# A change to a kernel

A Trainium2 kernel in raw Bass. Each change is traced through the code before it is run; then its result is given, and at the end why.

## The inputs

From the reference program:

~~~python
D_MODEL = 1024
BATCH = 1
SEQ = 256
DEPTH = 2
HEAD_DIM = 64
N_HEADS_GDN = 6
N_HEADS_DSW = 6
N_HEADS_SB = 4
D_GDN = N_HEADS_GDN * HEAD_DIM
D_DSW = N_HEADS_DSW * HEAD_DIM
D_SB = N_HEADS_SB * HEAD_DIM
D_MIX = D_GDN + D_DSW + D_SB
CONV_WIDTH = 4
GDN_CHUNK = 64
DSW_CONFIGS = ((128, 1), (512, 4), (2048, 16))
SB_BLOCK = 128
D_FF = 2816
N_EXPERTS = 8
TOP_K = 2
MOE_D_FF = 3584
PLE_DIM = 256
N_DENSE = (DEPTH + 1) // 2
N_MOE = DEPTH // 2
RMS_EPS = 1e-6
IN_SPLITS = (D_GDN,) * 4 + (N_HEADS_GDN,) * 2 + (D_DSW,) * 3 + (D_SB,) * 3
D_IN = 4 * D_GDN + 2 * N_HEADS_GDN + 3 * D_DSW + 3 * D_SB
kernel_name = 'hybrid_gdn_dilated_stickbreaking_moe'
F32 = jnp.float32
_drawn_inputs = setup_inputs
def setup_inputs(seed: int = 0) -> dict:
    key = jax.random.key(seed)
    ks = jax.random.split(key, 24)
    def nrm(k, shape, scale):
        return scale * jax.random.normal(k, shape, F32)
    dt = jnp.exp(jax.random.uniform(ks[6], (DEPTH, N_HEADS_GDN), F32, math.log(1e-3), math.log(1e-1)))
    return {
        'x': nrm(ks[0], (BATCH, SEQ, D_MODEL), 1.0),
        'p': nrm(ks[1], (DEPTH, BATCH, SEQ, PLE_DIM), 1.0),
        'attn_norm_w': 1.0 + nrm(ks[2], (DEPTH, D_MODEL), 0.02),
        'w_in': nrm(ks[3], (DEPTH, D_MODEL, D_IN), D_MODEL ** -0.5),
        'conv_w': nrm(ks[4], (DEPTH, CONV_WIDTH, 3 * D_GDN), CONV_WIDTH ** -0.5),
        'a_log': jnp.log(jax.random.uniform(ks[5], (DEPTH, N_HEADS_GDN), F32, 1.0, 16.0)),
        'dt_bias': dt + jnp.log(-jnp.expm1(-dt)),
        'gdn_norm_w': 1.0 + nrm(ks[7], (DEPTH, HEAD_DIM), 0.02),
        'dsw_norm_w': 1.0 + nrm(ks[8], (DEPTH, HEAD_DIM), 0.02),
        'sb_norm_w': 1.0 + nrm(ks[9], (DEPTH, HEAD_DIM), 0.02),
        'w_out': nrm(ks[10], (DEPTH, D_MIX, D_MODEL), D_MIX ** -0.5),
        'ffn_norm_w': 1.0 + nrm(ks[11], (DEPTH, D_MODEL), 0.02),
        'ffn_w1': nrm(ks[12], (N_DENSE, D_MODEL, D_FF), D_MODEL ** -0.5),
        'ffn_w3': nrm(ks[13], (N_DENSE, D_MODEL, D_FF), D_MODEL ** -0.5),
        'ffn_w2': nrm(ks[14], (N_DENSE, D_FF, D_MODEL), D_FF ** -0.5),
        'router_w': nrm(ks[15], (N_MOE, D_MODEL, N_EXPERTS), D_MODEL ** -0.5),
        'moe_w1': nrm(ks[16], (N_MOE, N_EXPERTS, D_MODEL, MOE_D_FF), D_MODEL ** -0.5),
        'moe_w3': nrm(ks[17], (N_MOE, N_EXPERTS, D_MODEL, MOE_D_FF), D_MODEL ** -0.5),
        'moe_w2': nrm(ks[18], (N_MOE, N_EXPERTS, MOE_D_FF, D_MODEL), MOE_D_FF ** -0.5),
        'ple_proj': nrm(ks[19], (DEPTH, PLE_DIM, D_MODEL), PLE_DIM ** -0.5),
        'ple_norm_w': 1.0 + nrm(ks[20], (DEPTH, D_MODEL), 0.02),
        'ple_gate': nrm(ks[21], (DEPTH, D_MODEL, D_MODEL), D_MODEL ** -0.5),
        'final_norm_w': 1.0 + nrm(ks[22], (D_MODEL,), 0.02),
    }
def setup_inputs(seed=0):
    import zlib
    import numpy as np
    out = dict(_drawn_inputs(seed))
    spreads = {}
    factors = {'gdn_norm_w': 18.714,
     'dsw_norm_w': 8.245,
     'sb_norm_w': 9.881,
     'ple_norm_w': 200.0,
     'final_norm_w': 22.621,
     'ffn_norm_w': 4.719}
    for name, (base, spread) in spreads.items():
        noise = np.random.default_rng([zlib.crc32(name.encode()), seed]).standard_normal(out[name].shape)
        drawn = base * np.exp(spread * noise) if base else spread * noise
        out[name] = jnp.asarray(drawn.astype(out[name].dtype))
    for name, factor in factors.items():
        out[name] = (out[name] * factor).astype(out[name].dtype)
    return out
~~~

## The kernel

This version passes the check below. Parts that the changes do not touch are left out, as marked.

~~~python
from contextlib import ExitStack
import numpy as np
import concourse.bass as bass
from concourse import mybir
ALU = mybir.AluOpType
ACT = mybir.ActivationFunctionType
F32 = mybir.dt.float32
F32R = mybir.dt.float32r
I32 = mybir.dt.int32
AX_X = mybir.AxisListType.X
P = 128
T, D = 256, 1024
NB = T // P
KC = D // P
# ... lines 15 to 63 left out
        before = self.last.get(bank)
# ... lines 65 to 80 left out
EARLY, LATE = (0, 1), (2, 3)
# ... lines 82 to 88 left out
def mixer_tiles(t, L):
# ... lines 90 to 93 left out
    turn_tiles(t, 3 * L, [(c, (4, 5, 6, 7)[c]) for c in EARLY + LATE] if L == 0 else [(c, c) for c in LATE])
# ... lines 95 to 145 left out
    for m in range(2):
        for b in range(NB):
            t.add(("WO", L, b, m), 4 + 2 * m + b, "v")
        for c in (EARLY, LATE)[m]:
            t.add(("T", 3 * L + 1, c), c, "av")
def ple_tiles(t, L):
    for m in range(2):
        for b in range(NB):
            t.add(("PP", L, b, m), 2 * m + b, "")
        turn_tiles(t, 3 * L + 2, [(c, 4 + c) for c in (EARLY, LATE)[m]])
# ... lines 156 to 212 left out
            tile["before"], tile["back"] = t.last[tile["bank"]], 1
# ... lines 214 to 228 left out
    for L in range(DEPTH):
# ... lines 230 to 264 left out
    before, signals = len(order), early[0]
# ... lines 266 to 273 left out
    after = order[before:]
    turns = order[:before]
    return dict(before=[key for key in turns if key[0] != "SCRATCH"], turns=turns, each=each, after=after, last=last,
                until=until, turn=turn,
                per_signal=per_signal)
# ... lines 279 to 332 left out
def build(nc, x, stream, experts, columns, rows, final_w, consts, out):
# ... lines 334 to 336 left out
    in_round, after = plan["turns"] + plan["each"], plan["turns"] + plan["after"]
# ... lines 338 to 342 left out
    with ExitStack() as ctx:
        def sb(name, shape, dt=F32):
            return ctx.enter_context(nc.sbuf_tensor(name, shape, dt))
        def sem(name):
            return ctx.enter_context(nc.semaphore(name))
        ps = ctx.enter_context(nc.psum_tensor("ps", [P, 8, 512], F32))
# ... lines 349 to 358 left out
        hn = sb("hn", [P, NB, D])
# ... lines 360 to 380 left out
        sizes = dict(xc=CQ * (T + 3) + 1, qkv=CQ * T, att=CA * T, z=NB * DG, dva=NB * HW * (HD + 1), sva=NB * DS,
                     dec=1536, mt=1536, xt=1536, xi=1536, ab=24, em=30, lnp=12, beta=12, g=12, gc=18, xa=12,
# ... lines 383 to 388 left out
        work = sb("work", [P, off])
# ... lines 390 to 398 left out
        rrow = hn[:, 0, 0:T]
# ... lines 400 to 407 left out
        pbuf = area("xc", 0, 1536)
        coupling, small_t, small, outer = (area("xc", 256 * i, 256) for i in range(4))
        vt = area("xc", 1536, NB * DG).rearrange("p (b c) -> p b c", b=NB)
        dec, mt, xt, xi = area("dec"), area("mt"), area("xt"), area("xi")
# ... lines 412 to 417 left out
        o = hn
# ... lines 419 to 434 left out
        osq = (attn[:, KC * T + 768:KC * T + 1536], area("dec", 0, NB * DG), attn[:, KC * T + 1536:KC * T + 2048])
# ... lines 436 to 480 left out
        xg = hn[:, 0, :]
        nil = part(place["mt"][0], D)
        row_gate = part(R0 + 200 + 256, NB * TOPK)
        f0 = place["dec"][0]
# ... lines 485 to 488 left out
        s_cst, s_blank = sem("constants_landed"), sem("zero_square_ready")
# ... lines 490 to 496 left out
        s_vstep, s_astep, s_pstep = sem("vector_step"), sem("scalar_step"), sem("gpsimd_step")
# ... lines 498 to 531 left out
        def bank(key, start=0, width=512):
            return ps[:, tiles.at[key]["bank"], start:start + width]
# ... lines 534 to 668 left out
        def _(pool):
# ... lines 670 to 710 left out
            def mixers(L):
# ... lines 712 to 727 left out
                for g in range(GS):
                    pool.wait_ge(s_dexp, GS * L + g + 1)
                    d = dec[:, GW * g:GW * g + GW].rearrange("p (s i) -> p s i", s=3)
# ... lines 731 to 799 left out
            pool.dma_start(x_rows.rearrange("(b p) c -> p b c", p=P), hn[:, :, :]).then_inc(s_xrow, 16)
# ... lines 801 to 823 left out
        def _(act):
            st = Count(s_astep)
            split = Split(split_upper)
            def squares_of(occ, m, items=None):
                for b in range(NB):
                    residual_ready(act, occ, b, m, items)
                    nc.scalar.activation(hn[:, b, 512 * m:512 * m + 512], h[:, b, 512 * m:512 * m + 512], ACT.Square,
                                         accum_out=area("rs", 64 + 2 * m + b, 1)).then_inc(s_sumsq, 1)
            def turned_residual(occ, which, items=None):
                if occ == 0:
                    act.wait_ge(s_cols, 16)
                for c in which:
                    key = ("T", occ, c)
                    filled(act, key, items)
                    for k in (2 * c, 2 * c + 1):
                        ins = nc.scalar.activation(xh[:, T * k:T * k + T], bank(key, T * (k % 2), T), ACT.Copy,
                                                   scale=col(COL_NORM(occ) + k))
                    ins.then_inc(s_free["a"], 1)
# ... lines 842 to 858 left out
            def mixers(L):
                if L == 0:
                    turned_residual(0, EARLY)
                    split.behind(("T", 0, 3), most=1)
                    turned_residual(0, LATE)
# ... lines 864 to 866 left out
                else:
                    squares_of(3, 1)
                    turned_residual(3, LATE)
# ... lines 870 to 896 left out
                for g in range(GS):
                    drained(act, ("R", L, g), "v")
                    d = dec[:, GW * g:GW * g + GW]
# ... lines 900 to 956 left out
                for lev in range(SMALL, NLEV):
                    for g in range(GS):
# ... lines 959 to 962 left out
                        nc.scalar.copy(pbuf[:, at], bank(("P", L, lev, g), 0, GW)).then_inc(s_free["a"], 1)
# ... lines 964 to 1002 left out
                turned_residual(3 * L + 1, EARLY)
                squares_of(3 * L + 1, 1)
                turned_residual(3 * L + 1, LATE)
                if L == 0:
                    split.behind(("WO", L, 1, 1))
            def ple(L, items=None):
                occ = 3 * L + 2
                squares_of(occ, 0, items)
                turned_residual(occ, EARLY, items)
                squares_of(occ, 1, items)
                turned_residual(occ, LATE, items)
                split.behind(("PP", L, 1, 1), items)
                act.wait_ge(s_rstd, occ + 1)
                for m in range(2):
# ... lines 1017 to 1023 left out
                    if m == 0:
                        split.behind(key, items)
                        squares_of(occ + 1, 0)
                        if L == 0:
                            turned_residual(3, EARLY)
# ... lines 1029 to 1043 left out
            for b in range(NB):
                nc.scalar.activation(hn[:, b, :], h[:, b, :], ACT.Copy, scale=area("rstd", b, 1)).then_inc(s_hn, 1)
# ... lines 1046 to 1116 left out
        def _(dve):
# ... lines 1118 to 1125 left out
            def turned_residual(occ, which, items=None):
                for c in which:
                    key = ("T", occ, c)
                    drained(dve, key, "a", items)
                    for k in (2 * c, 2 * c + 1):
                        ins = nc.vector.scalar_tensor_tensor(out=xl[:, T * k:T * k + T], in0=bank(key, T * (k % 2), T),
                                                             scalar=col(COL_NORM(occ) + k),
                                                             in1=xh[:, T * k:T * k + T].bitcast(F32), op0=ALU.mult,
                                                             op1=ALU.subtract)
                    ins.then_inc(s_free["v"], 1)
# ... lines 1136 to 1167 left out
            def decays(L):
# ... lines 1169 to 1176 left out
                for g in range(GS):
                    filled(dve, ("R", L, g))
                    for k, b, at in group_heads(g):
                        ins = nc.vector.tensor_scalar(dec[:, system_at(k, b)],
# ... lines 1181 to 1213 left out
            def keys_with_keys(L):
# ... lines 1215 to 1217 left out
                for g in range(GS):
                    filled(dve, ("KK", L, g))
                    dve.wait_ge(s_dec, GS * L + g + 1)
                    for k, b, at in group_heads(g):
                        ins = nc.vector.scalar_tensor_tensor(out=mt[:, system_at(k, b)], in0=bank(("KK", L, g), at, P),
                                                             scalar=area("beta", b * HG + k, 1),
                                                             in1=dec[:, system_at(k, b)], op0=ALU.mult, op1=ALU.mult)
                    ins.then_inc(s_free["v"], 1)
            def queries_with_keys(L):
                for g in range(GS):
                    filled(dve, ("QK", L, g))
                    drained(dve, ("KK", L, g), "v")
                    d = dec[:, GW * g:GW * g + GW]
# ... lines 1231 to 1380 left out
                    vb = heads(v[:, b, :], count)
                    ins = nc.vector.tensor_tensor(vb, vb, per_head(area("rs", start + b * count, count), count), ALU.mult)
                    if n == 1:
                        if b:
                            ins.then_inc(s_o, 1)
                    else:
                        ins.then_inc(st.sem, st.up())
                if n != 1:
                    step()
                    v = v.rearrange("p b (h e) -> p b h e", h=count)
                    nc.vector.tensor_tensor(v, v, head_weight(L, 1 if n == 0 else 2), ALU.mult).then_inc(s_o, 1)
            def turned_output(L, c):
                first, count, _ = OUT_TILES[c]
                drained(dve, ("OT", L, c), "a")
                at = slice(T * first, T * first + T * count)
                nc.vector.tensor_tensor(xl[:, at], bank(("OT", L, c), 0, T * count), xh[:, at].bitcast(F32),
                                        ALU.subtract).then_inc(s_free["v"], 1)
            def add_to_residual(key, b, m, it=None):
                filled(dve, key, it)
                v = h[:, b, 512 * m:512 * m + 512]
                nc.vector.tensor_tensor(v, v, bank(key), ALU.add).then_inc(s_free["v"], 1)
            def mixers(L):
                if L:
                    residual_ready(dve, 3 * L, 1, 1, None)
                nc.vector.memset(xc[:, :, 0:3], 0.0).then_inc(st.sem, st.up())
                step()
                if L == 0:
                    turned_residual(0, EARLY)
                    split.behind(("T", 0, 3), most=1)
                turned_residual(3 * L, LATE)
                split.behind(("T", 3 * L, 3))
                gates(L)
                split.behind(("J", L, 1, 0))
                for t in range(3):
                    convolved(L, t)
                    split.behind(("I", L, t))
                decays(L)
                squares_of_qk(L)
                split.behind(("I", L, 3))
                split.behind(("I", L, 4))
                key_factors(L)
                split.behind(("I", L, 5))
                keys_with_keys(L)
                convolved(L, 3)
                split.behind(("I", L, 6))
                convolved(L, 4)
                queries_with_keys(L)
                split.behind(("I", L, 7))
                late_channels(L, 7)
                split.behind(("I", L, 8))
                decayed_keys(L)
                late_channels(L, 8)
                late_channels(L, 9)
                split.behind(("I", L, 9))
                biased_scores(L)
                split.ahead(2)
                delta(L)
                output_heads(L)
                for m in range(2):
                    for b in range(NB):
                        add_to_residual(("WO", L, b, m), b, m)
                    if m == 0:
                        split.behind(("WO", L, 1, m))
                    turned_residual(3 * L + 1, (EARLY, LATE)[m])
                if L == 0:
                    split.behind(("WO", L, 1, 1))
            def ple(L, items=None):
                turned_residual(3 * L + 2, EARLY, items)
                turned_residual(3 * L + 2, LATE, items)
                split.behind(("PP", L, 1, 1), items)
                for m in range(2):
                    for b in range(NB):
                        drained(dve, ("PG", L, b, m), "a", items)
                        if m:
                            dve.wait_ge(s_ple, 4 * L + b + 1)
                        nc.vector.tensor_tensor(sgp[b], sig[b], bank(("PP", L, b, m)), ALU.mult).then_inc(s_free["v"], 1)
                        drained(dve, ("PP", L, b, m), "v", items)
                        v = h[:, b, 512 * m:512 * m + 512]
                        nc.vector.tensor_tensor(v, v, sgp[b], ALU.add).then_inc(s_ple, 1)
                    if m == 0:
# ... lines 1461 to 1467 stand in the diff
            row_of_rstd(("RB", DEPTH))
            for f in range(NF):
                filled(dve, ("H", f))
                nc.vector.tensor_tensor(ffs[f % 2], bank(("H", f), 0, T), rrow, ALU.mult).then_inc(s_ffa, 1)
                dve.wait_ge(s_ffs, f + 1)
                if f >= 2:
                    dve.wait_ge(s_ffg, f - 1)
                nc.vector.tensor_tensor(ffp[f % 2], ffs[f % 2], bank(("H", f), T, T), ALU.mult).then_inc(s_free["v"], 1)
                drained(dve, ("H", f), "v")
                nc.vector.tensor_copy(gh[:, f % 2, :], ffp[f % 2]).then_inc(st.sem, st.up())
                step()
                nc.vector.tensor_tensor(gl[:, f % 2, :], ffp[f % 2], gh[:, f % 2, :].bitcast(F32),
                                        ALU.subtract).then_inc(s_ffg, 1)
                split.behind(("H", f))
            for m in range(2):
                for b in range(NB):
                    filled(dve, ("Y2", b, m))
                    v = h[:, b, 512 * m:512 * m + 512]
                    nc.vector.scalar_tensor_tensor(out=v, in0=bank(("Y2", b, m)), scalar=area("rstd", b, 1), in1=v,
                                                   op0=ALU.mult, op1=ALU.add).then_inc(s_free["v"], 1)
            split.behind(("Y2", 1, 1))
            ple(0)
            dve.wait_ge(s_router, 1)
            nc.vector.tensor_tensor(rl, cols[:, COL_ROUTER:NCOL], rh.bitcast(F32), ALU.subtract).then_inc(s_router, 1)
            mixers(1)
            dve.wait_ge(s_rstd, 5)
            def gathered(when, it):
                for half in range(2):
                    drained(dve, ("GA", when, half), "a", it)
                    for q in range(4):
                        k = 4 * half + q
                        ins = nc.vector.scalar_tensor_tensor(out=xl[:, P * k:P * k + P], in0=bank(("GA", when, half), P * q, P),
                                                             scalar=col(COL_NORM(4) + k),
                                                             in1=xh[:, P * k:P * k + P].bitcast(F32), op0=ALU.mult,
                                                             op1=ALU.subtract)
                    ins.then_inc(s_free["v"], 1)
            def product(ph, j, it):
                drained(dve, ("A", ph, j), "a", it)
                filled(dve, ("B", ph, j), it)
                nc.vector.tensor_tensor(mg[j % 2], ms[j % 2], bank(("B", ph, j)), ALU.mult).then_inc(s_free["v"], 1)
            def first_selection():
                for b in range(NB):
                    ins = nc.vector.tensor_scalar(pick[:, b, :], cc("slots"), posi[:, b, 0:1], None, ALU.is_equal)
                ins.then_inc(s_pick, 1)
            def last_selection(i):
                for b in range(NB):
                    ins = nc.vector.tensor_scalar(pickg[:, b, :], cc("slots"), posi[:, b, bass.ds(i, 1)],
                                                  gati[:, b, bass.ds(i, 1)], ALU.is_equal, ALU.mult)
                ins.then_inc(s_pick, 1)
            def row_numbers():
                nc.vector.tensor_copy(token[:, :], cc("token")).then_inc(st.sem, st.up())
                nc.vector.tensor_scalar(ranked[:, 0], rank, 0.5, None, ALU.is_lt).then_inc(st.sem, st.up())
                nc.vector.tensor_scalar(past, pos1, P + 0.5, None, ALU.is_gt).then_inc(st.sem, st.up())
                nc.vector.scalar_tensor_tensor(out=moved, in0=oidx, scalar=float(NE), in1=cc("expert"), op0=ALU.add,
                                               op1=ALU.subtract).then_inc(st.sem, st.up())
                step()
                nc.vector.tensor_tensor(ranked[:, 1], sel, ranked[:, 0], ALU.subtract).then_inc(st.sem, st.up())
                nc.vector.tensor_tensor(item_of, past, moved.unsqueeze(1).broadcast_to([P, NB, NE]),
                                        ALU.mult).then_inc(st.sem, st.up())
                nc.vector.scalar_tensor_tensor(out=past, in0=past, scalar=-float(P), in1=pos1, op0=ALU.mult,
                                               op1=ALU.add).then_inc(st.sem, st.up())
                step()
                nc.vector.tensor_tensor(item_of, item_of, cc("expert").unsqueeze(1).broadcast_to([P, NB, NE]),
                                        ALU.add).then_inc(st.sem, st.up())
                step()
                for k in range(TOPK):
                    nc.vector.tensor_tensor(chosen[:, 0, k], ranked[:, k], item_of, ALU.mult).then_inc(st.sem, st.up())
                    nc.vector.tensor_tensor(chosen[:, 1, k], ranked[:, k], past, ALU.mult).then_inc(st.sem, st.up())
                    nc.vector.tensor_tensor(chosen[:, 2, k], ranked[:, k], gate, ALU.mult).then_inc(st.sem, st.up())
                step()
                for a in range(3):
                    nc.vector.tensor_reduce(of_rank[:, a], chosen[:, a], AX_X, ALU.add).then_inc(st.sem, st.up())
                nc.vector.tensor_scalar(y_limit, tabf[:, MORE + 3:MORE + 4], -0.5, None, ALU.add).then_inc(st.sem, st.up())
                step()
                item, place_in, g = (of_rank[:, a].rearrange("p k b -> p (k b)") for a in range(3))
                nc.vector.tensor_copy(row_gate, g).then_inc(st.sem, st.up())
                nc.vector.scalar_tensor_tensor(out=slot_row, in0=place_in, scalar=float(NI), in1=item, op0=ALU.mult,
                                               op1=ALU.add).then_inc(st.sem, st.up())
                nc.vector.scalar_tensor_tensor(out=y_row, in0=item, scalar=float(P), in1=place_in, op0=ALU.mult,
                                               op1=ALU.add).then_inc(st.sem, st.up())
# ... lines 1548 to 1673 left out
                    split.behind(("YY", ph, 1), it)
            split.behind(("A", "first", 0))
            split.behind(("B", "first", 0))
            dve.wait_ge(s_tab, 1)
            items = dve.value_load(table[0:1, MORE + 3:MORE + 4], min_val=NE - 1, max_val=NE - 1 + MORE)
            split.in_round()
            with dve.Fori(0, items) as i:
                rest_of_item("each", i)
            split.after()
            last_selection(items)
            rest_of_item("last", items)
            ple(1, items)
            dve.wait_ge(s_rstd, 7)
            dve.wait_ge(s_fw, 16)
            for b in range(NB):
                nc.vector.scalar_tensor_tensor(out=res[:, b, :], in0=h[:, b, :], scalar=area("rstd", b, 1), in1=finw,
                                               op0=ALU.mult, op1=ALU.mult).then_inc(s_res, 1)
        @block.tensor
        def _(pe):
            def opened(key, it=None):
                before = tiles.at[key]["before"]
                if before is None:
                    return
                back = tiles.at[key]["back"]
                for who, count in before["drained"].items():
                    pe.wait_ge(s_free[who], through(count - back * per_drain[who], it, per_drain[who]))
            def turned_residual(occ, which, items=None):
                residual_ready(pe, occ, NB - 1, which[0] // 2, items)
                for c in which:
                    opened(("T", occ, c), items)
                    for q in range(4):
                        k, b = 2 * c + q // 2, q % 2
                        ins = pe.transpose(bank(("T", occ, c), P * q, P), h[:, b, P * k:P * k + P], ident)
                    ins.then_inc(s_fill, 1)
            def row_of_rstd(key, occ):
                opened(key)
                pe.wait_ge(s_rstd, occ + 1)
                for b in range(NB):
                    ins = pe.matmul(bank(key, P * b, P), area("rstd", b, 1).broadcast_to([P, P]), ident, start=True, stop=True)
                ins.then_inc(s_fill, 1)
            def chunk_ready(turned, k, items=None):
                if turned is not None and k % 2 == 0:
                    drained(pe, turned + (k // 2,), "v", items)
            def product(out, a, b, start, stop):
                (ah, al), (bh, bl) = a, b
                pe.matmul(out, ah, bh, start=start, stop=False)
                pe.matmul(out, ah, bl, start=False, stop=False)
                return pe.matmul(out, al, bh, start=False, stop=stop)
            def upper_products(out, x, w, start):
                (xu, xd), (wu, _) = x, w
                pe.matmul(out, xu, wu, start=start, stop=False)
                return pe.matmul(out, xd, wu, start=False, stop=False)
            def lower_product(out, x, w, stop):
                return pe.matmul(out, x[0], w[1], start=False, stop=stop)
            def x_part(start, width):
                return xh[:, start:start + width], xl[:, start:start + width]
            def both_blocks(keys, name, width, items=None, turned=None, between=None):
                for half in range(2):
                    upper_ready(pe, name + (half,), items)
                    for b, key in enumerate(keys):
                        if half == 0:
                            opened(key, items)
                        for q in range(4):
                            k = 4 * half + q
                            if between is not None and (half, b, q) == between[0]:
                                between[1]()
                            if b == 0:
                                chunk_ready(turned, k, items)
                            upper_products(bank(key, 0, width), x_part(T * k + P * b, P),
                                           weights(name + (half,), width * q, width), k == 0)
                        if b == 0:
                            ready(pe, name + (half,), items)
                        for q in range(4):
                            k = 4 * half + q
                            ins = lower_product(bank(key, 0, width), x_part(T * k + P * b, P),
                                                weights(name + (half,), width * q, width), k == KC - 1)
                        if half:
                            ins.then_inc(s_fill, 1)
                    if half == 0:
                        ins.then_inc(s_used, 1)
# ... lines 1754 to 1760 stand in the diff
                    ready(pe, ("I", L, t))
                    opened(("I", L, t))
                    for c in (2 * t, 2 * t + 1):
                        if c < CQ + CA:
                            for k in range(KC):
                                ins = product(bank(("I", L, t), T * (c % 2), T),
                                              weights(("I", L, t), P * (KC * (c % 2) + k), P), x_part(T * k, T), k == 0,
                                              k == KC - 1)
                    ins.then_inc(s_fill, 1)
                for t in range(3):
                    channels(t)
                opened(("G", L))
                if L == 0:
                    pe.wait_ge(s_cst, 16)
                pe.wait_ge(s_g, L + 1)
                g12 = area("g")
                for b in range(NB):
                    pe.matmul(bank(("G", L), HG * b, HG), cc("upto"), g12[:, HG * b:HG * b + HG], start=True, stop=True)
                pe.matmul(bank(("G", L), 2 * HG, HG), ones, g12[:, 0:HG], start=True, stop=True).then_inc(s_fill, 1)
                for g in range(GS):
                    opened(("R", L, g))
                    for k, b, at in group_heads(g):
                        ins = pe.matmul(bank(("R", L, g), at, P), area("g", b * HG + k, 1).broadcast_to([P, P]),
                                        cc("upto"), start=True, stop=True)
                    ins.then_inc(s_fill, 1)
                channels(3)
                channels(4)
                channels(5)
                opened(("N2", L))
                pe.wait_ge(s_sq, L + 1)
                for b in range(NB):
                    for c in range(HG):
                        ins = pe.matmul(bank(("N2", L), 2 * HG * b + 2 * c, 2), squares[:, T * c + P * b:T * c + P * b + P],
                                        cc("headsum")[:, 0:P:HD], start=True, stop=True)
                ins.then_inc(s_fill, 1)
                channels(6)
                inner_products(L, "KK", 3)
                channels(7)
                inner_products(L, "QK", 0)
                channels(8)
                for c in range(3):
                    turned_qkv(L, c)
                channels(9)
                token_major(1, DW)
                window_products(L)
                stick_products(L)
                token_major(2, DS)
            def inner_products(L, kind, first):
                pe.wait_ge(s_silu, 3 * L + 2)
                for g in range(GS):
                    opened((kind, L, g))
                    for k, b, at in group_heads(g):
                        tok = slice(P * b, P * b + P)
                        ins = pe.matmul(bank((kind, L, g), at, P), qkv[lanes(k), 3 + k // 2, tok],
                                        qkv[lanes(k), first + k // 2, tok], start=True, stop=True)
                    ins.then_inc(s_fill, 1)
            def stick_products(L):
                for k in range(HS):
                    opened(("Z", L, k))
                    q, kk = att[lanes(k), 6 + k // 2, :], att[lanes(k), 8 + k // 2, :]
                    pe.matmul(bank(("Z", L, k), 0, T), kk[:, 0:P], q, start=True, stop=True)
                    pe.matmul(bank(("Z", L, k), T, P), kk[:, P:T], q[:, P:T], start=True, stop=True).then_inc(s_fill, 1)
            def window_products(L):
                pe.wait_ge(s_scaled, 7 * L + 7)
                pe.wait_ge(s_late, 3 * L + 3)
                for k in range(HW):
                    opened(("D", L, k))
                    q, kk = att[lanes(k), k // 2, :], att[lanes(k), 3 + k // 2, :]
                    pe.matmul(bank(("D", L, k), 0, P), q[:, 0:P], kk[:, 0:P], start=True, stop=True)
                    pe.matmul(bank(("D", L, k), P, T), q[:, P:T], kk, start=True, stop=True).then_inc(s_fill, 1)
            def turned_qkv(L, c):
                opened(("V", L, c))
                if c == 0:
                    pe.wait_ge(s_silu, 3 * L + 3)
                for k in range(3):
                    src = qkv[:, 6 + k, P * c:P * c + P] if c < 2 else qkv[:, 3 + k, 0:P]
                    ins = pe.transpose(bank(("V", L, c), P * k, P), src, ident)
                ins.then_inc(s_fill, 1)
            def lanes(k):
                return slice(HD * (k % 2), HD * (k % 2) + HD)
            def delta(L):
# ... lines 1842 to 1899 left out
                            key = ("WO", L, b, m)
                            if k == 0:
                                opened(key)
                            ins = product(bank(key), x_part(T * k + P * b, P), weights(("WO", L, m, k // 4), 512 * (k % 4), 512),
                                          k == 0, k == 5)
                            if k == 5:
                                ins.then_inc(s_fill, 1)
                        if k == 3:
                            ins.then_inc(s_used, 1)
                for lev in range(SMALL, NLEV):
                    for g in range(GS):
                        pe.wait_ge(s_cm, GS * ((NLEV - SMALL) * L + lev - SMALL) + g + 1)
                        if lev == SMALL:
                            pe.wait_ge(s_xin[0], 16 * L + 16)
                        else:
                            drained(pe, ("X", L, lev - 1, g), "v")
                        group("P", lev, g, cm, xi)
                        if lev > SMALL:
                            group("Y", lev - 1, g, xi, None)
                    for g in range(GS):
                        if lev == SMALL:
                            pe.wait_ge(s_xin[1], 16 * L + 16)
                        drained(pe, ("P", L, lev, g), "a")
                        if lev > SMALL:
                            drained(pe, ("Y", L, lev - 1, g), "a")
                        if lev < NLEV - 1:
                            update("X", lev, g, xt, pbuf, 0)
                        else:
                            update("Y", lev, g, pbuf, xt, 1)
                        for kind, k in aside(lev, g):
                            beside(kind, k)
                def heads_of(key, wait, lhs, rhs, out=None, which=range(HG)):
                    opened(key)
                    wait()
                    for n, k in enumerate(which):
                        dst = bank(key, HD * n, HD) if out is None else out(k)
                        ins = pe.matmul(dst, lhs(k), rhs(k), start=True, stop=True)
                    ins.then_inc(s_fill, 1)
                def system(ap, b):
                    return lambda k: ap[:, system_at(k, b)]
                def state(k):
                    return s1[lanes(k), HD * (k // 2):HD * (k // 2) + HD]
                drained_y = lambda: [drained(pe, ("Y", L, NLEV - 1, g), "v") for g in range(GS)]
                turned_output(0)
                turned_output(1)
                heads_of(("W0", L), lambda: (drained_y(), pe.wait_ge(s_vt, NB * L + 1)), system(xt, 0),
                         lambda k: vt[:, 0, HD * k:HD * k + HD])
                output_products(0, 0)
                heads_of(("S", L), lambda: drained(pe, ("W0", L), "v"), lambda k: kd[:, HD * k:HD * k + HD],
                         lambda k: vn[:, 0, HD * k:HD * k + HD],
                         lambda k: ps[lanes(k), tiles.at[("S", L)]["bank"], HD * (k // 2):HD * (k // 2) + HD])
                output_products(0, 1)
                def with_state(name, first):
                    for parity in range(2):
                        heads_of((f"{name}{parity}", L), lambda: drained(pe, ("S", L), "a"),
                                 lambda k: qkv[lanes(k), first + k // 2, P:T], state, which=range(parity, HG, 2))
                with_state("KS", 3)
                opened(("U", L))
                for k in range(HS):
                    pe.wait_ge(s_aT, HS * L + k + 1)
                    v = sva[:, :, HD * k:HD * k + HD]
                    pe.matmul(bank(("U", L), HD * k, HD), zs(k)[:, 0:P], v[:, 0, :], start=True, stop=True)
                    pe.matmul(bank(("U", L), DS + HD * k, HD), zs(k)[:, P:T], v[:, 0, :], start=True, stop=False)
                    ins = pe.matmul(bank(("U", L), DS + HD * k, HD), zs(k)[:, T:384], v[:, 1, :], start=False, stop=True)
                ins.then_inc(s_fill, 1)
                with_state("QS", 0)
                heads_of(("W1", L), lambda: pe.wait_ge(s_rr, L + 1), system(xt, 1), lambda k: rr[:, HD * k:HD * k + HD])
                heads_of(("O0", L), lambda: None, system(dec, 0), lambda k: vn[:, 0, HD * k:HD * k + HD])
                output_products(0, 2)
                heads_of(("O1", L), lambda: drained(pe, ("W1", L), "v"), system(dec, 1),
                         lambda k: vn[:, 1, HD * k:HD * k + HD])
                turned_output(4)
                output_products(1, 0, 1, 2)
                output_products(0, 6, 7)
                turned_output(2)
                turned_output(3)
                output_products(1, 6, 7)
                output_products(0, 3, 4, 5)
                output_products(1, 3)
                turned_residual(3 * L + 1, EARLY)
# ... lines 1980 to 1990 stand in the diff
                ready(pe, ("PP", L), items)
                for m in range(2):
                    for b in range(NB):
                        key = ("PP", L, b, m)
                        opened(key, items)
                        for k in range(PLE // P):
                            ins = product(bank(key), weights(("PT", L), T * k + P * b, P),
                                          weights(("PP", L), D * k + 512 * m, 512), k == 0, k == 1)
                        ins.then_inc(s_fill, 1)
                    turned_residual(3 * L + 2, (EARLY, LATE)[m], items)
                for m in range(2):
                    both_blocks([("PG", L, b, m) for b in range(NB)], ("PG", L, m), 512, items,
                                None if m else ("T", 3 * L + 2),
                                ((1, 0, 0), lambda: turned_residual(3, EARLY)) if m and L == 0 else None)
            pe.wait_ge(s_blank, 1)
            zero_products(12)
            pe.wait_ge(s_ident, 16)
            mixers(0)
            def dense_down(f):
                pe.wait_ge(s_ffg, f + 1)
                ready(pe, ("w2", f // 2))
                for m in range(2):
                    for b in range(NB):
                        if f == 0:
                            opened(("Y2", b, m))
                        ins = product(bank(("Y2", b, m)), (gh[:, f % 2, P * b:P * b + P], gl[:, f % 2, P * b:P * b + P]),
                                      weights(("w2", f // 2), D * (f % 2) + 512 * m, 512), f == 0, f == NF - 1)
                        if f == NF - 1:
                            ins.then_inc(s_fill, 1)
                if f % 2 and f < NF - 1:
                    ins.then_inc(s_used, 1)
            def dense_up(f, side, ks):
                for k in ks:
                    ins = product(bank(("H", f), T * side, T), weights(("w13", f), P * (KC * side + k), P),
                                  x_part(T * k, T), k == 0 and (side == 0 or f >= 2),
                                  k == KC - 1 and (side == 1 or f >= 2))
                return ins
            early, late = range(KC // 2), range(KC // 2, KC)
            for f in range(2):
                opened(("H", f))
                ready(pe, ("w13", f))
                for c in EARLY:
                    drained(pe, ("T", 1, c), "v")
                dense_up(f, 0, early)
                if f == 0:
                    turned_residual(1, LATE)
                dense_up(f, 1, early)
            for c in LATE:
                drained(pe, ("T", 1, c), "v")
            for f in range(NF):
                if f >= 2:
                    opened(("H", f))
                    ready(pe, ("w13", f))
                    dense_up(f, 0, early)
                dense_up(f, 0, late)
                dense_up(f, 1, range(KC) if f >= 2 else late).then_inc(s_fill, 1)
                if f == 0:
                    row_of_rstd(("RB", DEPTH), 1)
                else:
                    dense_down(f - 1)
            dense_down(NF - 1)
            ple(0)
            mixers(1)
            opened(("LG",))
            pe.wait_ge(s_router, 2)
            for k in range(KC):
                if k == KC // 2:
                    turned_residual(4, LATE)
                chunk_ready(("T", 4), k)
                at = slice(NE * k, NE * k + NE)
                ins = product(bank(("LG",), 0, T)[0:NE], (rh[:, at], rl[:, at]), x_part(T * k, T), k == 0, k == KC - 1)
            ins.then_inc(s_fill, 1)
            opened(("LT",))
            drained(pe, ("LG",), "a")
            for b in range(NB):
                ins = pe.transpose(bank(("LT",), NE * b, NE), logits[:, P * b:P * b + P], ident[0:NE, 0:NE])
            ins.then_inc(s_fill, 1)
            opened(("POS",))
            pe.wait_ge(s_sel, 1)
            pe.matmul(bank(("POS",), 0, NE), cc("upto"), sel[:, 0, :], start=True, stop=True)
# ... lines 2071 to 2075 left out
            def first_gather():
                pe.wait_ge(s_pick, 1)
                pe.wait_ge(s_hn, NB)
                for half in range(2):
                    key = ("GA", "first", half)
                    opened(key)
                    for q in range(4):
                        k = 4 * half + q
                        for b in range(NB):
                            ins = pe.matmul(bank(key, P * q, P), hn[:, b, P * k:P * k + P], pick[:, b, :], start=(b == 0),
# ... lines 2086 to 2262 left out
~~~

## The check

Each version is built for the chip and then run in the instruction-level simulator with its race detector on. The run must end, and the outputs must be finite and agree with the reference within bounds. A version can fail by a data race, a semaphore race, a deadlock, NaN or inf, wrong values, a read of memory that it has not written, or a refusal by the build. The simulator fills memory that was never written with NaN and refuses most reads of bytes that still belong to an earlier tile.

## Change 1, to the kernel above

~~~diff
--- before.py
+++ after.py
@@ -1461,7 +1461,7 @@
                         split.behind(("PG", L, 1, m), items)
                         if L == 0:
                             turned_residual(3, EARLY)
-            nc.vector.memset(hn[:, 0, 0:P], 0.0).then_inc(s_blank, 1)
+            nc.vector.memset(dec[:, 0:P], 0.0).then_inc(s_blank, 1)
             dve.wait_ge(s_cols, 16)
             nc.vector.memset(dva[:, :, :, HD], 1.0).then_inc(st.sem, st.up())
             mixers(0)
@@ -1754,7 +1754,7 @@
             def projections(L):
                 def token_major(g, width, turned=None, between=None):
                     both_blocks([("J", L, b, g) for b in range(NB)], ("J", L, g), width, None, turned, between)
-                late = ((0, 1, 2), lambda: turned_residual(3 * L, LATE))
+                late = ((0, 1, 2), lambda: turned_residual(3 * L, LATE)) if L else None
                 token_major(0, DG + 2 * HG, ("T", 3 * L), late)
                 row_of_rstd(("RB", L), 3 * L)
                 def channels(t):
@@ -1980,11 +1980,13 @@
                 output_products(1, 4, 5)
             def zero_products(count):
                 for _ in range(count):
-                    pe.matmul(ps[:, 7, 0:P], hn[:, 0, 0:P], hn[:, 0, 0:P], start=True, stop=True)
+                    pe.matmul(ps[:, 0, 0:P], dec[:, 0:P], dec[:, 0:P], start=True, stop=True)
             def mixers(L):
                 if L == 0:
                     turned_residual(0, EARLY)
-                    zero_products(8)
+                    zero_products(6)
+                    turned_residual(0, LATE)
+                    zero_products(5)
                 projections(L)
                 delta(L)
             def ple(L, items=None):
~~~

### Trace

1. Hunks in order.
   - Vector: the opening memset that raises `s_blank` moves from `hn[:, 0, 0:P]` to `dec[:, 0:P]`, with the same increment.
   - Tensor, `projections`: `late` becomes None for L == 0 and is unchanged for L == 1.
   - Tensor, `zero_products`: output moves from bank 7 to bank 0, columns 0 to 127; both operands become `dec[:, 0:P]`.
   - Tensor, `mixers(0)`: 8 zero products become 6, then `turned_residual(0, LATE)`, then 5 more.

2. Are the new operands written and legal? `dec = area("dec")` has 1536 columns by `sizes`, and `dec[:, GW * g:GW * g + GW]` shows it is two-dimensional. `dec[:, 0:P]` is therefore 128 by 128. `work = sb("work", [P, off])` is F32, as `hn` is, and `system(dec, 0)` already feeds `dec` to a matmul. The memset covers all 128 columns, and `pe.wait_ge(s_blank, 1)` stands before `zero_products(12)`; the later 6 and 5 follow it on the same queue. No unwritten byte is read.

3. Can anything overwrite `dec[:, 0:P]` while the 23 zero products (12 + 6 + 5) read it? The first printed writer is `decays(0)`, after `filled(dve, ("R", L, g))`. The R fill rides on a matmul issued after all zero products and after the J products. The Trainium skill's TensorE page states that matmuls start and complete in program order, so that increment follows the last read. ScalarE touches `dec` only after `drained(act, ("R", L, g), "v")`, and GpSimd only after `s_dexp`. The other printed names over this area, `osq` and `f0`, belong to head output and the final result. Early writers in omitted lines cannot be checked.

4. Does dropping the `hn` memset leave a reader without data? `hn` was only the zero operand here; the printed readers (`x_rows` DMA, `first_gather`, `rrow`) take later writes. ScalarE's squares into `hn` now have no zero-product read to avoid.

5. Does bank 0 belong to anyone during the zero products? For L == 0, `(c, (4, 5, 6, 7)[c])` puts T(0,0) to T(0,3) in banks 4 to 7. ScalarE and VectorE drain only those four at this time. Every other tile is filled by TensorE later in program order, and readers of bank 0 wait for such a fill. A later group opens with `start=True`, so leftover zeros and set bits do not enter its sum. Bank 7 would now hold T(0,3) during the last 5 products; the move to bank 0 keeps those writes off it.

6. Does the order of fill increments still match the plan? Formerly TensorE raised `s_fill` for T(0,0), T(0,1), then, at `(half, b, q) == (0, 1, 2)`, T(0,2) and T(0,3), then J at half 1 by `if half: ins.then_inc(s_fill, 1)`. Now it is T(0,0), T(0,1), T(0,2), T(0,3), then J(0), J(1). The sequence is identical. Zero products increment nothing. `s_used` still rises once at the end of half 0.

7. Could the earlier LATE turn deadlock? It waits in `residual_ready(pe, 0, 1, 1)` for x's second half, and calls `opened` for banks 6 and 7. For L == 0 the T tiles cover EARLY + LATE in the opening `turn_tiles` call, and the same `opened` conditions formerly had to hold before any J fill, so no drain of a J tile could have been required. ScalarE and VectorE do EARLY, then `split.behind(("T", 0, 3), most=1)`, then LATE; TensorE's transposes wait on none of that work. Splitting that waited on `s_used` would have to precede J's half 0 in the former order too, which is unaltered.

8. Does `late` parse and act correctly? The conditional covers the whole tuple, so L == 0 gives None, and `between is not None and ...` skips. At half 1, b == 0, k = 4 and 6 call `chunk_ready` for T(0,2) and T(0,3), both already issued. For L == 1 the pair remains, so T(3,2) and T(3,3) are turned exactly once. T(0,LATE) is also turned once.

9. Neighbours: `turned_residual(0, LATE)` reads `h` and `ident`, the latter behind `pe.wait_ge(s_ident, 16)`. No wait was removed.

10. Nothing fails in the printed lines. The riskiest new access is the read of `dec[:, 0:P]` against the decay writes, closed by `filled(dve, ("R", L, g))`. The remaining doubt is an early user of that area or another zero-product call in omitted lines. The forecast is a pass.

Verdict before the run: it passes the check (chance of passing: 88 in 100).

### Result

The version passed the check. It also gave the right result on a Trainium2 chip.

## Why change 1 passed

A near version failed with a data race:

~~~text
RaceCondition: Single-core race (core 0)
WRITE(work) without proper synchronization with prior op READ(work) which is PE instruction #12, but this WRITE is only synchronized with PE instructions through #0.
Prior Instruction I-5036 :  PE Matmult out=[dt.float32@ps_set:[[4096, 128], [1, 128]]] in=[dt.float32@work_set:[[15778, 128], [1, 128]], dt.float32@work_set:[[15778, 128], [1, 128]]] start_tensor_calc=True stop_tensor_calc=True tile_size=(128, 128) tile_position=(0, 0) 
Current Instruction I-3154 : DVE Memset out=[dt.float32@work_set:[[15778, 128], [259, 9], [1, 3]]] mode=Const constant=0  update:S[vector_step]++1
~~~

From that version to this one:

~~~diff
--- before.py
+++ after.py
@@ -1462,5 +1462,5 @@
                         if L == 0:
                             turned_residual(3, EARLY)
-            nc.vector.memset(pbuf[:, 0:P], 0.0).then_inc(s_blank, 1)
+            nc.vector.memset(dec[:, 0:P], 0.0).then_inc(s_blank, 1)
             dve.wait_ge(s_cols, 16)
             nc.vector.memset(dva[:, :, :, HD], 1.0).then_inc(st.sem, st.up())
@@ -1981,5 +1981,5 @@
             def zero_products(count):
                 for _ in range(count):
-                    pe.matmul(ps[:, 0, 0:P], pbuf[:, 0:P], pbuf[:, 0:P], start=True, stop=True)
+                    pe.matmul(ps[:, 0, 0:P], dec[:, 0:P], dec[:, 0:P], start=True, stop=True)
             def mixers(L):
                 if L == 0:
~~~

The easiest break is the scratch the zero products read, since nothing on VectorE waits for those reads directly. The near version shows it. There the operand was `pbuf[:, 0:P]`, and `pbuf = area("xc", 0, 1536)` lies on the convolution buffer. VectorE's `mixers(0)` starts with `nc.vector.memset(xc[:, :, 0:3], 0.0)`, with no printed wait on TensorE. The message names that Memset (I-3154, `[259, 9], [1, 3]`) against a Matmult (I-5036) reading 128 columns of the same tensor, `work`, whose row step is 15778. So the pair is certain, and the rule broken comes from the message: a write needs synchronization with the earlier read.

This version reads `dec[:, 0:P]`. The first printed writer after the blanking memset is `decays(0)`, behind `filled(dve, ("R", L, g))`. That R fill is issued on TensorE after all 12 + 6 + 5 zero products; the TensorE page says matmuls start and complete in program order, so the wait covers every such read. `hn` in the starting kernel was not in the `xc` area either.

Bank 0 is safe too: the tiles T(0,0) to T(0,3) use banks 4 to 7, and the later fills come on the same queue. The fill order stays T(0,0) to T(0,3), then J.

The trace in hindsight. The forecast was right. Step 3 decided it: the R fill orders the `dec` writes behind the reads. Step 5 closed the bank move and step 6 the fill order. Step 3 left early writers in omitted lines open; the clean race-detector run settles that for this program. Step 7 leaned on the bodies of `residual_ready` and `split` and on the tile plan that `opened` reads, which are not fully printed; the run ending settles the deadlock doubt. The correct result on a Trainium2 chip is reported separately.

To carry over. When warm-up matmuls read a borrowed scratch area, find the first later writer of every buffer aliased to those bytes and the wait that puts it behind the last read; here `xc` had none printed, while `dec` had the R fill.
